# A change to a kernel

A Trainium2 kernel in Tile. Each change is traced through the code before it is run; then its result is given, and at the end why.

## The inputs

From the reference program:

~~~python
D_MODEL = 2048
BATCH = 1
SEQ = 512
DEPTH = 1
CTX_LEN = 256
GRID_W = 64
HEAD_DIM = 128
DA_HEADS = 8
DA_HALF = HEAD_DIM // 2
MLA_HEADS = 8
MLA_NOPE = 128
MLA_ROPE = 64
MLA_V = 128
Q_RANK = 384
KV_RANK = 256
ROPE_DIM = 64
ROPE_BASE = 10000.0
D_FF = 5632
CONV_W = 3
N_MOD = 6
EPS = 1e-6
Q_BLOCK = 128
DA_WIDTH = DA_HEADS * HEAD_DIM
MLA_WIDTH = MLA_HEADS * MLA_V
MIX_WIDTH = DA_WIDTH + MLA_WIDTH
MLA_QK = MLA_NOPE + MLA_ROPE
IN_WIDTH = 3 * DA_WIDTH + Q_RANK + KV_RANK + MLA_ROPE
DA_SCALE = 1.0 / math.sqrt(DA_HALF)
MLA_SCALE = 1.0 / math.sqrt(MLA_QK)
kernel_name = "hybrid_diffattn_mla_convffn_dit_layer"
_drawn_inputs = setup_inputs
def setup_inputs(seed: int = 0) -> dict:
    key = jax.random.key(seed)
    ks = jax.random.split(key, 24)
    f32 = jnp.float32
    def nrm(k, shape, fan_in, gain=1.0):
        return (gain * fan_in ** -0.5) * jax.random.normal(k, shape, f32)
    def gain(k, shape):
        return 1.0 + 0.05 * jax.random.normal(k, shape, f32)
    L = DEPTH
    return {
        "x": jax.random.normal(ks[0], (BATCH, SEQ, D_MODEL), f32),
        "c": jax.random.normal(ks[1], (BATCH, D_MODEL), f32),
        "ctx": jax.random.normal(ks[2], (BATCH, CTX_LEN, D_MODEL), f32),
        "c_ctx": jax.random.normal(ks[3], (D_MODEL,), f32),
        "w_ada": nrm(ks[4], (L, D_MODEL, N_MOD * D_MODEL), D_MODEL, 0.5),
        "b_ada": 0.02 * jax.random.normal(ks[5], (L, N_MOD * D_MODEL), f32),
        "norm1_w": gain(ks[6], (L, D_MODEL)),
        "w_in": nrm(ks[7], (L, D_MODEL, IN_WIDTH), D_MODEL),
        "q_norm_w": gain(ks[8], (L, Q_RANK)),
        "kv_norm_w": gain(ks[9], (L, KV_RANK)),
        "w_uq": nrm(ks[10], (L, Q_RANK, MLA_HEADS * MLA_QK), Q_RANK),
        "w_ukv": nrm(ks[11], (L, KV_RANK, MLA_HEADS * (MLA_NOPE + MLA_V)), KV_RANK),
        "lambda_q1": 0.1 * jax.random.normal(ks[12], (L, DA_HALF), f32),
        "lambda_k1": 0.1 * jax.random.normal(ks[13], (L, DA_HALF), f32),
        "lambda_q2": 0.1 * jax.random.normal(ks[14], (L, DA_HALF), f32),
        "lambda_k2": 0.1 * jax.random.normal(ks[15], (L, DA_HALF), f32),
        "subln_w": gain(ks[16], (L, HEAD_DIM)),
        "w_o": nrm(ks[17], (L, MIX_WIDTH, D_MODEL), MIX_WIDTH),
        "norm2_w": gain(ks[18], (L, D_MODEL)),
        "w_up": nrm(ks[19], (L, D_MODEL, 2 * D_FF), D_MODEL),
        "conv_w": nrm(ks[20], (L, CONV_W, D_FF), CONV_W),
        "conv_b": 0.02 * jax.random.normal(ks[21], (L, D_FF), f32),
        "w_down": nrm(ks[22], (L, D_FF, D_MODEL), D_FF),
        "final_w": gain(ks[23], (D_MODEL,)),
    }
def setup_inputs(seed=0):
    import zlib
    import numpy as np
    out = dict(_drawn_inputs(seed))
    spreads = {}
    factors = {'norm1_w': 8.0,
     'q_norm_w': 8.0,
     'kv_norm_w': 8.0,
     'w_uq': 3.329,
     'lambda_q1': 7.862,
     'lambda_k1': 3.184,
     'lambda_q2': 64.0,
     'lambda_k2': 7.039,
     'subln_w': 6.104,
     'norm2_w': 3.615,
     'conv_b': 8.0}
    for name, (base, spread) in spreads.items():
        noise = np.random.default_rng([zlib.crc32(name.encode()), seed]).standard_normal(out[name].shape)
        drawn = base * np.exp(spread * noise) if base else spread * noise
        out[name] = __import__('jax').numpy.asarray(drawn.astype(out[name].dtype))
    for name, factor in factors.items():
        out[name] = (out[name] * factor).astype(out[name].dtype)
    return out
~~~

## The kernel

This version passes the check below. Parts that the changes do not touch are left out, as marked.

~~~python
import math
from contextlib import ExitStack
import concourse.bass as bass
import concourse.tile as tile
from concourse import mybir
from concourse.masks import make_identity
from concourse._compat import with_exitstack
F32 = mybir.dt.float32
F32R = mybir.dt.float32r
BF16 = mybir.dt.bfloat16
AF = mybir.ActivationFunctionType
ALU = mybir.AluOpType
AX = mybir.AxisListType
PSUM = bass.MemoryType.PSUM
P = 128
D = 2048
KT = D // P
T = 512
C = 256
TT = T + C
GRID_W = 64
NH = 8
# ... lines 23 to 27 left out
DA_SCALE = 1.0 / math.sqrt(64)
MLA_SCALE = 1.0 / math.sqrt(192)
NKEY = TT // P
NQT = T // P
# ... lines 32 to 44 left out
def layer_kernel(ctx: ExitStack, tc: tile.TileContext, small, rope, c_row, cc_row, x_t, ctx_t, ada, ada_k,
                 w_g0, w_f, w_v, w_uqn, w_uqr, w_ukv, w_o, w_up0, w_up, w_dn, out_t):
    nc = tc.nc
    pe, ve, sc, gp = nc.tensor, nc.vector, nc.scalar, nc.gpsimd
    cst = ctx.enter_context(tc.tile_pool(name="cst", bufs=1))
    dram = ctx.enter_context(tc.tile_pool(name="dram", bufs=1, space=bass.MemoryType.DRAM))
    ps_s = tc.alloc_tile_pool(name="ps_s", bufs=2, space=PSUM)
    ps_b = tc.alloc_tile_pool(name="ps_b", bufs=4, space=PSUM)
    n = [0]
    def nm(s):
        n[0] += 1
        return f"{s}{n[0]}"
    def s_tile():
        return ps_s.tile([P, 1024], F32, tag="s", name=nm("s"))
    nb = [4]
    def b_tile(tag="b", bufs=None):
        return ps_b.tile([P, 512], F32, tag=tag, name=nm(tag), bufs=bufs or nb[0])
    def split(dst_h, dst_l, src, scale=None):
        if scale is None:
            sc.copy(dst_h, src)
            ve.tensor_tensor(dst_l, src, dst_h.bitcast(F32), op=ALU.subtract)
        else:
            sc.mul(dst_h, src, scale)
            ve.scalar_tensor_tensor(out=dst_l, in0=src, scalar=scale, in1=dst_h.bitcast(F32),
                                    op0=ALU.mult, op1=ALU.subtract)
    def wblock(src, cols=1024, pool=None):
        pool, full = (pool, cols) if pool else (wp, 1024)
        raw = pool.tile([P, full], F32, tag="wr", name=nm("wr"), bufs=3 if full == 1024 else 2)
        nc.sync.dma_start(raw[:, :cols], src)
        hi = pool.tile([P, full], F32R, tag="wh", name=nm("wh"), bufs=3)
        lo = pool.tile([P, full], F32R, tag="wl", name=nm("wl"), bufs=3)
        split(hi[:, :cols], lo[:, :cols], raw[:, :cols])
        return hi, lo
    def split_tiles(pool, tags, shape, bufs, src, scale=None):
        hl = [pool.tile(shape, F32R, tag=g, name=nm(g), bufs=bufs) for g in tags]
        split(hl[0], hl[1], src, scale)
        return hl
    def mm3(out, st, mv, start, stop, skip=False):
        kw = {"skip_group_check": True} if skip else {}
        pe.matmul(out, st[0], mv[0], start=start, stop=False, **kw)
        pe.matmul(out, st[0], mv[1], start=False, stop=False, **kw)
        pe.matmul(out, st[1], mv[0], start=False, stop=stop, **kw)
    sm = ctx.enter_context(tc.tile_pool(name="sm", bufs=1))
    sm.tile([P, 88], F32, name="edge")
    rim = ctx.enter_context(tc.tile_pool(name="rim", bufs=1, side="right"))
    rim.tile([P, 120], F32, name="rim")
    rp = tc.alloc_tile_pool(name="rp", bufs=1, side="right")
    ropet = rp.tile([P, 2, T], F32, name="ropet")
    smt = cst.tile([P, NSMALL], F32, name="smt")
    nc.sync.dma_start(smt, small)
    def col(name, j=0):
        o = OFF[name] + j
# ... lines 97 to 103 stand in the diff
    modx = cst.tile([P, 96], F32, name="modx")
    modc = cst.tile([P, 16], F32, name="modc")
    a1 = cst.tile([P, 2 * KT], F32, name="a1")
    b1 = cst.tile([P, KT], F32, name="b1")
    a2 = cst.tile([P, KT], F32, name="a2")
    neglam = cst.tile([P, 1], F32, name="neglam")
    subs = cst.tile([P, 1], F32, name="subs")
    silu_c = dram.tile([1, D], F32, name="silu_c")
    q0_d = dram.tile([2, P, T], F32, name="q0_d")
    cq_d = [dram.tile([2, P, T], F32, name=f"cq_d{i}") for i in range(3)]
    ckv_d = [dram.tile([2, P, TT], F32, name=f"ckv_d{i}") for i in range(2)]
    x1_d = [dram.tile([P, T], F32, name=f"x1_d{i}") for i in range(KT)]
    o_d = [dram.tile([P, T], F32, name=f"o_d{h}") for h in range(NH)]
    kr_d = dram.tile([2, P, TT], F32, name="kr_d")
    k_d = [dram.tile([2, P, TT], F32, name=f"k_d{h}") for h in range(NH)]
    v_d = [dram.tile([4, P, 2, NKEY, P], F32, name=f"v_d{i}") for i in range(2)]
    def apply_rope(out, ps, tmp):
        t2 = tmp()
        ve.tensor_tensor(out, ps, ropet[:, 0, :], op=ALU.mult)
        ve.stream_shuffle(t2, ps, mask=[i ^ 16 for i in range(32)])
        ve.tensor_tensor(t2, t2, ropet[:, 1, :], op=ALU.mult)
        ve.tensor_tensor(out, out, t2, op=ALU.add)
    def exp_ln_tables():
        tc.keep_in_program_order(sc.preload_act_table_set("natural_log_exp_and_others"))
    def rstd(out, ssq, dim, t1, t2):
        sc.activation(out, ssq, AF.Ln, bias=epst, scale=1.0 / dim)
        sc.activation(out, out, AF.Exp, scale=-0.5)
        ve.tensor_scalar(out=t1, in0=ssq, scalar1=1.0 / dim, scalar2=EPS, op0=ALU.mult, op1=ALU.add)
        ve.scalar_tensor_tensor(out=t2, in0=out, scalar=-0.5, in1=out, op0=ALU.mult, op1=ALU.mult)
        ve.tensor_tensor(t2, t2, t1, op=ALU.mult)
        ve.scalar_tensor_tensor(out=out, in0=t2, scalar=1.5, in1=out, op0=ALU.add, op1=ALU.mult)
    def gemv(pool, j, srcs, bufs=2):
        w = pool.tile([P, D], F32, tag="ada", name=nm("ada"), bufs=bufs)
        nc.sync.dma_start(w, ada[j])
        for i, (vec, dst) in enumerate(srcs):
# ... lines 139 to 141 left out
    ap_ = tc.alloc_tile_pool(name="ap", bufs=32, side="right")
    def a2k(dt=F32):
        return ap_.tile([P, 512], dt, tag="a2k", name=nm("a2k"))
# ... lines 145 to 147 left out
    st = tc.alloc_tile_pool(name="st", bufs=1, reuse_waits="tile")
# ... lines 149 to 156 left out
    ve.tensor_scalar(out=b1, in0=smt[:, OFF["b_ada"] + 16:OFF["b_ada"] + 32], scalar1=1.0, scalar2=None, op0=ALU.add)
# ... lines 158 to 166 left out
    def scales(u, ws=None):
        ws = ws or columns(u)
# ... lines 169 to 174 left out
        ws = []
# ... lines 176 to 181 left out
        ws = []
        for hf in range(2):
# ... lines 184 to 189 left out
        for hf, w in enumerate(ws):
# ... lines 191 to 194 left out
        ws = rows(kt)
        dst = [m[:, kt:kt + 1] for m in (modx, modc)]
# ... lines 197 to 200 left out
        wt = st.tile([P, KT, P], F32, tag="wt", name=nm("wt"), bufs=1)
# ... lines 202 to 209 left out
    with tc.manual_schedule(engines={mybir.EngineType.PE, mybir.EngineType.Activation, mybir.EngineType.DVE,
                                     mybir.EngineType.SP}):
# ... lines 212 to 214 left out
        for kt in range(KT):
# ... lines 216 to 233 left out
        for kt in range(KT):
# ... lines 235 to 248 left out
        for c0, c1 in ((0, T), (T, TT)):
# ... lines 250 to 272 left out
        ve.tensor_tensor_reduce(out=lt, in0=smt[:, o:o + 64], in1=smt[:, o + 64:o + 128], op0=ALU.mult,
                                op1=ALU.add, scale=1.0, scalar=0.0, accum_out=ls[:, i:i + 1])
    tc.keep_in_program_order(sc.activation(ls, ls, AF.Exp))
    ve.tensor_tensor(neglam, ls[:, 1:2], ls[:, 0:1], op=ALU.subtract)
    ve.tensor_scalar(out=neglam, in0=neglam, scalar1=-LAMBDA_INIT, scalar2=None, op0=ALU.add)
    ve.tensor_scalar(out=subs, in0=col("sub"), scalar1=1.0 - LAMBDA_INIT, scalar2=None, op0=ALU.mult)
    hx, hc = [], []
# ... lines 280 to 282 left out
    for kt in range(KT):
# ... lines 284 to 300 left out
        wh, wl = g0w[kt]
# ... lines 302 to 307 left out
    wp = ctx.enter_context(tc.tile_pool(name="wp", bufs=3, reuse_waits="tile"))
# ... lines 309 to 311 left out
    wready = []
# ... lines 313 to 322 left out
    kv = tc.alloc_tile_pool(name="kv", bufs=1, reuse_waits="tile")
    kvs = tc.alloc_tile_pool(name="kvs", bufs=2, reuse_waits="tile")
# ... lines 325 to 327 left out
    def next_gemv(pool, count):
        for _ in range(count):
            j = next(gv, None)
            if j is not None:
                gemv(pool, j, [(cb, modx)])
    lo, hi = slice(0, 64), slice(64, 128)
    def rtmp():
        return kv.tile([P, T], F32, tag="rt", name=nm("rt"), bufs=2)
# ... lines 336 to 338 left out
        kh, kl = (kvs.tile([P, TT], F32R, tag=g, name=nm(g)) for g in ("kh", "kl"))
# ... lines 340 to 345 left out
    def stacked_queries(pool, q, scale, bufs=2):
        qs = [pool.tile([P, T], F32R, tag=f"qs{i}", name=nm("qs"), bufs=bufs) for i in range(2)]
        for i, (r, o) in enumerate(((lo, hi), (hi, lo))):
            sc.mul(qs[i][r], q[r], scale)
            ve.scalar_tensor_tensor(out=qs[i][o], in0=q[r], scalar=scale, in1=qs[i][r].bitcast(F32),
                                    op0=ALU.mult, op1=ALU.subtract)
        return qs
# ... lines 353 to 361 left out
        t2 = kv.tile([P, TT], F32, tag="nq", name=nm("n2"), bufs=1)
# ... lines 363 to 365 left out
            hl = [kvs.tile([P, TT], F32R, tag=g, name=nm(g))[:, :width] for g in ("kh", "kl")]
            split(hl[0], hl[1], t)
            put(dst[i], hl)
    ckv = []
# ... lines 370 to 379 left out
    def feature(lat, ctxo):
        for hf in range(2):
            wh, wl = next_block()
            for j in range(8):
                kt = hf * 8 + j
                w = (wh[:, j * P:(j + 1) * P], wl[:, j * P:(j + 1) * P])
                mm3(lat, w, hx[kt], kt == 0, kt == KT - 1)
                if ctxo is not None:
                    mm3(ctxo, w, hc[kt], kt == 0, kt == KT - 1)
        ahead(2)
    latent_norm(ckv, TT, KVR, "kvn", ckv_d)
    for f in range(7):
        lat, co = b_tile(), s_tile()
# ... lines 393 to 395 left out
    cq = []
    for i in range(3):
        lat = b_tile()
# ... lines 399 to 403 left out
    latent_norm(cq, T, QR, "qn", cq_d)
    for half in range(2):
        s0, s1, b0, b1_ = s_tile(), s_tile(), b_tile(), b_tile()
        vo = [s0[:, :512], s0[:, 512:], s1[:, :512], s1[:, 512:], b0, b1_]
        for kb in range(8):
            wh, wl = next_block()
            for j in range(2):
                kt = kb * 2 + j
                w = (wh[:, j * 512:(j + 1) * 512], wl[:, j * 512:(j + 1) * 512])
                for t in range(NKEY):
                    src, o = (hx[kt], t * P) if t < 4 else (hc[kt], (t - 4) * P)
                    mm3(vo[t], (src[0][:, o:o + P], src[1][:, o:o + P]), w, kt == 0, kt == KT - 1)
            next_gemv(kv, 1 if (half * 8 + kb) % 3 else 2)
        ahead(2)
        for t in range(NKEY):
            for i, g in enumerate(split_tiles(kvs, ("kh", "kl"), [P, 4, P], 2, vo[t].rearrange("p (h d) -> p h d", h=4))):
                (nc.sync, gp)[half].dma_start(v_d[half][:, :, i, t].rearrange("h p d -> p h d"), g.bitcast(F32))
    kvs.release()
    kv.release()
# ... lines 423 to 592 stand in the diff
        else:
            q = pool.tile([P, T], F32, tag="sq", name=nm("sq"), bufs=2)[:, :x.shape[1]]
            sc.square(q, x)
            gp.tensor_tensor(out=ss, in0=ss, in1=q, op=ALU.add)
    for dt in range(KT):
        ve.scalar_tensor_tensor(out=a2[:, dt:dt + 1], in0=modx[:, 64 + dt:65 + dt], scalar=1.0,
                                in1=col("n2", dt), op0=ALU.add, op1=ALU.mult)
    db = sm.tile([P, 8], F32, name="db")
    ve.tensor_tensor(db, modx[:, 56:64], modx[:, 48:56], op=ALU.add)
    HT = T // 2
    h0, h1 = slice(0, HT), slice(HT, T)
    halves = (h0, h1)
    x1, ss = [], wo.tile([P, T], F32, name="ss")
    gv = iter([80 + i for i in range(16)])
    def residual(dt):
        xr = wo.tile([P, T], F32, tag="xr", name=nm("xr"), bufs=4)
# ... lines 609 to 630 stand in the diff
        for i in range(4):
            dt = g * 4 + i
            gated(dt, outs[i], residual(dt))
            gp.dma_start(x1_d[dt], x1[dt])
            add_square(wo, ss, x1[dt], dt == 0)
    KBS = [kb for j in range(4) for kb in (j, j + 4)]
    jobs = [("o", kb) for kb in range(8)] + [("n", kb) for kb in KBS] + [("u", b) for b in range(4)]
    for ft in range(3, NFT):
        for k in range(7):
            jobs.append(("p", ft, k))
            c, n_ = ft // FC, (ft % FC) * 7 + k
            if c and n_ in DOWN_AFTER:
                jobs.append(("d", c - 1, DOWN_AFTER.index(n_)))
    jobs += [("f", th, dp) for th in range(2) for dp in range(8)]
    last = len(jobs)
    sources = {"o": lambda kb: w_o[3, kb], "n": lambda kb: w_up0[kb], "u": lambda b: w_up[0, b % 2, b // 2],
               "d": lambda c, dp: w_dn[c, dp], "f": lambda th, dp: w_dn[NFC - 1, dp]}
    items_a, items_b = [], []
# ... lines 649 to 658 left out
    class Ring:
# ... lines 660 to 663 left out
        def pump(self):
            while self.n < len(self.items):
                if self.n >= self.bufs and self.left[self.items[self.n - self.bufs][0]]:
                    return
                key, src, uses = self.items[self.n]
# ... lines 669 to 677 left out
    hf, hx, t1, t2, t3, t4 = ([None] * KT for _ in range(6))
    spare, acts, live, sums_, ready = [], {}, {}, {}, {}
# ... lines 680 to 682 left out
        n_ = FEATURES.index(kt)
# ... lines 684 to 687 left out
        hx[kt] = (a2k(F32R), a2k(F32R, apb) if kt >= 8 else
                  mem["hp"].tile([P, T], F32R, tag="h12", name=nm("h12"), bufs=8))
    def normed(kt, c=slice(0, T)):
        ve.scalar_tensor_tensor(out=hf[kt][:, c], in0=x1[kt][:, c], scalar=a2[:, kt:kt + 1], in1=mem["r"][:, c],
                                op0=ALU.mult, op1=ALU.mult)
    def high(t, src, b=None):
# ... lines 694 to 697 left out
    def lower(t, src, b=None):
        hh, hl = t[:, h0].bitcast(F32), t[:, h1]
# ... lines 700 to 703 left out
    def parts(kt, f, cs=(0, 1)):
# ... lines 705 to 710 left out
        def first():
            t1[j] = a2k(F32R, apb)
            for t in (t3, t2, t4):
                t[j] = spare.pop(0) if spare else b2k(F32R)
            ve.tensor_tensor(d1, c[:, h1], a[:, h1], op=ALU.add)
        def second():
            ve.tensor_tensor(d3, a[:, h0], a[:, h1], op=ALU.subtract)
            high(t1[j], d1, b1_)
# ... lines 719 to 731 left out
        for _ in range(count):
            if queue:
                queue.pop(0)()
    def classical(out, kt, w, start, stop, cs=(0, 1)):
# ... lines 736 to 739 left out
        sc.activation(t, g, AF.Identity, scale=col("cw", NFT + ft), bias=col("cb", ft))
        return t
    def convolve(ft, g, t):
        ve.scalar_tensor_tensor(out=t[:, 1:], in0=g[:, :T - 1], scalar=col("cw", ft), in1=t[:, 1:],
                                op0=ALU.mult, op1=ALU.add)
        ve.scalar_tensor_tensor(out=t[:, :T - 1], in0=g[:, 1:], scalar=col("cw", 2 * NFT + ft), in1=t[:, :T - 1],
                                op0=ALU.mult, op1=ALU.add)
# ... lines 747 to 751 left out
        ve.tensor_tensor(t, t, u, op=ALU.mult)
        hl = [mem["ff"].tile([P, T], F32R, tag=g_, name=nm(g_), bufs=5) for g_ in ("ah", "al")]
# ... lines 754 to 756 left out
        ve.tensor_tensor(hl[1], t, hl[0].bitcast(F32), op=ALU.subtract)
# ... lines 758 to 763 left out
        ve.tensor_tensor(b, a, b, op=ALU.add)
# ... lines 765 to 794 left out
        key = ({1: "w21", 4: "w12", 5: "w22"}[k], ft)
# ... lines 796 to 806 left out
                hi, lo = ([wp.tile([P, 1024], F32R, tag=g, name=nm(g), bufs=3)] for g in ("wh", "wl"))
# ... lines 808 to 822 left out
    def last_projection(i):
        kb, w = jobs[i][1], [h[0] for h in ready[i][:2]]
# ... lines 825 to 831 left out
        outs, xr = live["o"], live["xr"]
# ... lines 833 to 836 left out
        def square(src, c=slice(0, T)):
            if c.start == 0:
                live["q"] = wo.tile([P, T], F32, tag="sq", name=nm("sq"), bufs=2)
            sc.square(live["q"][:, c], src[:, c])
            return live["q"]
# ... lines 842 to 853 left out
        po = s[:, :T]
        both(2)
        q1 = put(1)
        pe.matmul(po, ones32, ss, start=True, stop=False, skip_group_check=True)
        pe.matmul(po, ones32, live["q0"], start=False, stop=False, skip_group_check=True)
        both(3, (6,))
        pe.matmul(po, ones32, q1, start=False, stop=False, skip_group_check=True)
        both(3, (7,))
        q2 = put(2)
        pe.matmul(po, ones32, q2, start=False, stop=False, skip_group_check=True)
# ... lines 864 to 869 left out
        mem["ff"] = tc.alloc_tile_pool(name="ff", bufs=1, reuse_waits="tile")
        hp = mem["hp"] = tc.alloc_tile_pool(name="hp", bufs=1, side="right", reuse_waits="tile")
# ... lines 872 to 891 left out
        kb, n_ = jobs[i][1], KBS.index(jobs[i][1])
# ... lines 893 to 899 left out
        new = [KBS[n_ + 1] * 2 + j for j in range(2)] if n_ < 7 else []
        for kt in new:
# ... lines 902 to 906 left out
        for kt in new:
# ... lines 908 to 912 left out
    def third_tile(i):
# ... lines 914 to 919 left out
        if b == 1:
            mem["hp"].release()
            mem["mm"] = tc.alloc_tile_pool(name="mm", bufs=1, side="right", reuse_waits="tile")
# ... lines 923 to 1017 left out
        th, dp = jobs[i][1:]
        c, n_ = halves[th], i - (last - 16)
        outs = live.setdefault("f", {})
# ... lines 1021 to 1104 left out
    with tc.manual_schedule(engines={mybir.EngineType.PE, mybir.EngineType.Activation, mybir.EngineType.DVE,
# ... lines 1106 to 1112 left out
        for i, job in enumerate(jobs):
            if job == ("n", 0):
# ... lines 1115 to 1117 left out
                ps_b = tc.alloc_tile_pool(name="ps_m", bufs=3, space=PSUM, reuse_waits="tile")
# ... lines 1119 to 1196 left out
~~~

## The check

Each version is built for the chip and then run in the instruction-level simulator with its race detector on. The run must end, and the outputs must be finite and agree with the reference within bounds. A version can fail by a data race, a semaphore race, a deadlock, NaN or inf, wrong values, a read of memory that it has not written, or a refusal by the build. The simulator fills memory that was never written with NaN and refuses most reads of bytes that still belong to an earlier tile. Tile gives a tile its slot at its first write; tiles of one tag take their slots in the order in which the code first writes them, while other ready work may be reordered; a deadlock over slots is found when the kernel is built. The race detector takes semaphore waits and drains, with what follows from them, as order. Queue order serves between TensorE's matmuls and transposes, except in the row-tile case below; on another engine it does not order a compute instruction's write after an earlier compute instruction's read, whatever the distance. It also counts as data races, when nothing orders them, two engines on one PSUM bank and 32-partition quadrant, reads included; two matmuls from different row tiles of one tiling mode into one bank and quadrant; and two Pool instructions in which different Q7 cores both read or both write the same 16 partitions, the cores being counted from each operand's start partition. A wait on an engine's compute instruction covers its earlier compute instructions. Most reads of SBUF or PSUM bytes last written under another tensor's name are refused, padding included.

## Change 1, to the kernel above

~~~diff
--- before.py
+++ after.py
@@ -97,7 +97,8 @@
         return smt[:, o:o + 1]
     ident = cst.tile([P, P], F32, name="ident")
     make_identity(nc, ident)
-    ones32 = cst.tile([P, P], F32, name="ones32")
+    onesr = cst.tile([P, P], F32R, name="ones32")
+    ones32 = onesr.bitcast(F32)
     ve.memset(ones32, 1.0)
     epst = cst.tile([P, 1], F32, name="epst")
     ve.memset(epst, EPS)
@@ -423,170 +424,425 @@
     hcp.release()
     ps_b.release()
     ps_b = tc.alloc_tile_pool(name="ps_a", bufs=1, space=PSUM, reuse_waits="tile")
-    def scores_softmax(mms, pool, tag, bufs, l):
-        s = s_tile()
+    plan = []
+    def at(t, f, *a):
+        plan.append((t, len(plan), f, a))
+    live = {}
+    def fetch(key, src, cols=1024):
+        raw = wp.tile([P, 1024], F32, tag="wr", name=nm("wr"), bufs=3)
+        nc.sync.dma_start(raw[:, :cols], src)
+        live[key] = [raw[:, :cols]]
+    def high_part(key):
+        raw = live[key][0]
+        hi = wp.tile([P, 1024], F32R, tag="wh", name=nm("wh"), bufs=3)[:, :raw.shape[1]]
+        sc.copy(hi, raw)
+        live[key].append(hi)
+    def low_part(key):
+        raw, hi = live[key]
+        lo = wp.tile([P, 1024], F32R, tag="wl", name=nm("wl"), bufs=3)[:, :raw.shape[1]]
+        ve.tensor_tensor(lo, raw, hi.bitcast(F32), op=ALU.subtract)
+        live[key] = hi, lo
+    def block(t, key, src, cols=1024):
+        at(t - 12, fetch, key, src, cols)
+        at(t - 3.4, high_part, key)
+        at(t - 2.2, low_part, key)
+    def split_at(t, pools, tags, shape, bufs, src, keep, scale=None, width=0.6):
+        def first():
+            hl = [p.tile(shape, F32R, tag=g, name=nm(g), bufs=bufs) for p, g in zip(pools, tags)]
+            keep(hl)
+            first.hl = hl
+            if scale is None:
+                sc.copy(hl[0], src())
+            else:
+                sc.mul(hl[0], src(), scale)
+        def second():
+            hl = first.hl
+            if scale is None:
+                ve.tensor_tensor(hl[1], src(), hl[0].bitcast(F32), op=ALU.subtract)
+            else:
+                ve.scalar_tensor_tensor(out=hl[1], in0=src(), scalar=scale, in1=hl[0].bitcast(F32), op0=ALU.mult,
+                                        op1=ALU.subtract)
+        at(t, first)
+        at(t + width, second)
+    def score(key, mms):
+        s = live[key] = s_tile()
+        mms = mms()
         for c0, c1 in ((0, T), (T, TT)):
             for i, (a, b) in enumerate(mms):
                 pe.matmul(s[:, c0:c1], a, b[:, c0:c1], start=i == 0, stop=i == len(mms) - 1)
-        m = sm.tile([P, 1], F32, tag="m", name=nm("m"), bufs=4)
-        ve.tensor_reduce(out=m, in_=s[:, :TT], axis=AX.X, op=ALU.max, negate=True)
-        p = pool.tile([P, TT], F32, tag=tag, name=nm(tag), bufs=bufs)
-        sc.activation(p, s[:, :TT], AF.Exp, bias=m, accum_out=l)
-        return p
-    def weighted_values(pool, ws, v, dst, last=False):
-        po = b_tile("po", 1)
+    def peak(key):
+        m = live[key, "m"] = sm.tile([P, 1], F32, tag="m", name=nm("m"), bufs=4)
+        ve.tensor_reduce(out=m, in_=live[key][:, :TT], axis=AX.X, op=ALU.max, negate=True)
+    def exponent(key, tag, bufs, l):
+        p = live[key, "p"] = dp.tile([P, TT], F32, tag=tag, name=nm(tag), bufs=bufs)
+        sc.activation(p, live[key][:, :TT], AF.Exp, bias=live[key, "m"], accum_out=l())
+    def softmax(t, key, mms, tag, bufs, l, tall):
+        at(t, score, key, mms)
+        at(t + tall + 0.1, peak, key)
+        at(t + tall + 1.2, exponent, key, tag, bufs, l)
+        return t + tall + 2.4
+    def turn(h, kt):
+        pt = live["pt", h] = b_tile("pt", 1)
+        for qt in range(NQT):
+            pe.transpose(pt[:, qt * P:(qt + 1) * P], live["w", h, qt][:, kt * P:(kt + 1) * P], ident)
+    def values(h, kt):
+        if kt == 0:
+            live["po", h] = b_tile("po", 1)
+        mm3(live["po", h], live["v", h](kt), live["wt", h, kt], kt == 0, kt == NKEY - 1)
+    def weighted_values(t, h, step, dst, done=None):
         for kt in range(NKEY):
-            pt = b_tile("f", 2) if last and kt % 3 else b_tile("pt", 1)
-            for qt in range(NQT):
-                pe.transpose(pt[:, qt * P:(qt + 1) * P], ws[qt][:, kt * P:(kt + 1) * P], ident)
-            wth, wtl = split_tiles(pool, ("wth", "wtl"), [P, T], 2, pt)
-            mm3(po, v(kt), (wth, wtl), kt == 0, kt == NKEY - 1)
-        sc.copy(dst, po)
+            t0 = t + step * kt
+            at(t0, turn, h, kt)
+            split_at(t0 + 0.55, (dp, dp), ("wth", "wtl"), [P, T], 2, lambda: live["pt", h],
+                     lambda hl, kt=kt: live.__setitem__(("wt", h, kt), hl), width=0.7)
+            at(t0 + step - 0.2, values, h, kt)
+        def out():
+            o = dst()
+            sc.copy(o, live["po", h])
+            if done:
+                done(o)
+        at(t + step * NKEY + 0.6, out)
+    dp = tc.alloc_tile_pool(name="dp", bufs=1, reuse_waits="tile")
     da = tc.alloc_tile_pool(name="da", bufs=1, reuse_waits="tile")
+    vals = lambda g: dp.tile([P, TT], F32R, tag=g, name=nm(g), bufs=2)
+    head_tile = lambda g: dp.tile([P, TT], F32, tag=g, name=nm(g), bufs=2)
+    SPANS = [17, 23.2, 23.2, 23.2, 23.2, 23.2, 23.2, 19] + [21, 22.8, 21, 22.8, 21, 22.8, 21, 16]
+    BASE = [sum(SPANS[:i]) for i in range(17)]
     klz = [da.tile([P, 2, TT], F32R, name=nm("klz")) for _ in range(2)]
     for t in klz:
         for i, r in enumerate((hi, lo)):
             gp.memset(t[r, i].bitcast(F32), 0.0)
-    def da_rtmp():
-        return da.tile([P, T], F32, tag="rt", name=nm("rt"), bufs=2)
-    def da_queries(h):
-        if h == 0:
-            qs = [da.tile([P, T], F32R, tag=f"qs{i}", name=nm("qs"), bufs=2) for i in range(2)]
-            for i in range(2):
-                nc.sync.dma_start(qs[i].bitcast(F32), q0_d[i])
-            return qs
-        lat = b_tile("f", 2)
-        feature(lat, None)
-        q = da_rtmp()
-        apply_rope(q, lat, da_rtmp)
-        return stacked_queries(da, q, DA_SCALE)
-    def da_head(h, qs):
+    def first_queries():
+        qs = live["q", 0] = [da.tile([P, T], F32R, tag=f"qs{i}", name=nm("qs"), bufs=2) for i in range(2)]
+        for i in range(2):
+            nc.sync.dma_start(qs[i].bitcast(F32), q0_d[i])
+    def load_keys(h):
         ks = da.tile([P, 2, TT], F32R, tag="ks", name=nm("ks"), bufs=2)
         kl = klz[h % 2]
         for i, r in enumerate((lo, hi)):
             nc.sync.dma_start(ks[r].bitcast(F32), k_d[h][0].rearrange("(i p) n -> p i n", i=2))
             nc.sync.dma_start(kl[r, i].bitcast(F32), k_d[h][1][r])
-        v = da.tile([P, 2, NKEY, P], F32R, tag="v", name=nm("v"), bufs=2)
-        nc.sync.dma_start(v.bitcast(F32), v_d[h // 4][h % 4])
-        ws = []
+        live["k", h] = ks, kl
+    def load_values(h):
+        hl = [vals(g) for g in ("vh", "vl")]
+        for i in range(2):
+            nc.sync.dma_start(hl[i].bitcast(F32), v_d[h // 4][h % 4][:, i].rearrange("p k d -> p (k d)"))
+        live["v", h] = lambda kt: [g[:, kt * P:(kt + 1) * P] for g in hl]
+    def da_feature(h, kt):
+        if kt == 0:
+            live["f", h] = b_tile("f", 2)
+        wh, wl = live["wf", h, kt // 8]
+        o = kt % 8 * P
+        mm3(live["f", h], (wh[:, o:o + P], wl[:, o:o + P]), hx[kt], kt == 0, kt == KT - 1)
+    def turned(t, src, tmp, keep):
+        def first():
+            first.q, first.t = tmp(), tmp()
+            ve.tensor_tensor(first.q, src(), ropet[:, 0, :], op=ALU.mult)
+            ve.stream_shuffle(first.t, src(), mask=[i ^ 16 for i in range(32)])
+        def second():
+            ve.tensor_tensor(first.t, first.t, ropet[:, 1, :], op=ALU.mult)
+            ve.tensor_tensor(first.q, first.q, first.t, op=ALU.add)
+            keep(first.q)
+        at(t, first)
+        at(t + 1.5, second)
+    def stacked_at(t, key, q, tile_, scale):
+        def top(i, r):
+            live.setdefault(key, []).append(tile_(i))
+            sc.mul(live[key][i][r], live[q][r], scale)
+        def bottom(i, r, o):
+            qs = live[key][i]
+            ve.scalar_tensor_tensor(out=qs[o], in0=live[q][r], scalar=scale, in1=qs[r].bitcast(F32), op0=ALU.mult,
+                                    op1=ALU.subtract)
+        for i, (r, o) in enumerate(((lo, hi), (hi, lo))):
+            at(t + 0.7 * i, top, i, r)
+            at(t + 0.7 * i + 0.8, bottom, i, r, o)
+    def da_tile(tag):
+        return da.tile([P, T], F32, tag=tag, name=nm(tag), bufs=2)
+    def da_norm(h, qt):
+        rl = live["rl", h, qt] = sm.tile([P, 2], F32, tag="rl", name=nm("rl"), bufs=4)
+        ve.reciprocal(rl, live["l", h, qt])
+    def da_second(h, qt):
+        p = live[("s", h, qt, 1), "p"]
+        gp.tensor_scalar(out=p, in0=p, scalar1=live["rl", h, qt][:, 1:2], scalar2=neglam, op0=ALU.mult, op1=ALU.mult)
+    def da_first(h, qt):
+        p = live[("s", h, qt, 0), "p"]
+        sc.mul(p, p, live["rl", h, qt][:, 0:1])
+    def da_sum(h, qt):
+        p, p1 = (live[("s", h, qt, i), "p"] for i in range(2))
+        gp.tensor_tensor(out=p, in0=p, in1=p1, op=ALU.add)
+        live["w", h, qt] = p
+    def da_mms(h, qt, i):
+        (ks, kl), q, c = live["k", h], live["q", h][i], slice(qt * P, qt * P + P)
+        return [(q[:, c], ks[:, i]), (q[:, c], kl[:, i])]
+    def da_sums(h, qt, i):
+        if i == 0:
+            live["l", h, qt] = sm.tile([P, 2], F32, tag="l", name=nm("l"), bufs=4)
+        return live["l", h, qt][:, i:i + 1]
+    FIRST = -9.0
+    at(FIRST, first_queries)
+    at(FIRST, load_keys, 0)
+    for hf in range(2):
+        live["wf", 1, hf] = wready.pop(0)
+    for h in range(NH):
+        b, step = BASE[h], SPANS[h] / 8
         for qt in range(NQT):
-            c = slice(qt * P, (qt + 1) * P)
-            l = sm.tile([P, 2], F32, tag="l", name=nm("l"), bufs=4)
-            ps = [scores_softmax([(qs[i][:, c], ks[:, i]), (qs[i][:, c], kl[:, i])], da, f"p{i}", (8, 3)[i],
-                                 l[:, i:i + 1]) for i in range(2)]
-            rl = sm.tile([P, 2], F32, tag="rl", name=nm("rl"), bufs=4)
-            ve.reciprocal(rl, l)
-            gp.tensor_scalar(out=ps[1], in0=ps[1], scalar1=rl[:, 1:2], scalar2=neglam, op0=ALU.mult, op1=ALU.mult)
-            ve.scalar_tensor_tensor(out=ps[0], in0=ps[0], scalar=rl[:, 0:1], in1=ps[1], op0=ALU.mult, op1=ALU.add)
-            ws.append(ps[0])
-        o = da.tile([P, T], F32, tag="o", name=nm("o"), bufs=2)
-        weighted_values(da, ws, lambda kt: (v[:, 0, kt], v[:, 1, kt]), o)
-        nc.sync.dma_start(o_d[h], o)
+            for i in range(2):
+                t = softmax(b + (2 * qt + i) * step, ("s", h, qt, i), lambda h=h, qt=qt, i=i: da_mms(h, qt, i),
+                            f"p{i}", (8, 3)[i], lambda h=h, qt=qt, i=i: da_sums(h, qt, i), 0.7)
+            at(t, da_norm, h, qt)
+            at(t + 0.2, da_second, h, qt)
+            at(t + 0.2, da_first, h, qt)
+            at(t + 1.5, da_sum, h, qt)
+        at(b + 2, load_values, h)
+        if h + 1 < NH:
+            at(b + 1, load_keys, h + 1)
+            f0, pace = (FIRST, 0.75) if h == 0 else (b - 6, (SPANS[h] - 0.3) / 16)
+            if h:
+                for hf in range(2):
+                    block(f0 + 8 * hf * pace, ("wf", h + 1, hf), w_f[7 + h, hf])
+            for kt in range(KT):
+                at(f0 + pace * kt, da_feature, h + 1, kt)
+            t = f0 + pace * KT
+            turned(t, lambda h=h: live["f", h + 1], lambda: da_tile("rt"),
+                   lambda q, h=h: live.__setitem__(("qr", h + 1), q))
+            stacked_at(t + 3, ("q", h + 1), ("qr", h + 1), lambda i: da.tile([P, T], F32R, tag=f"qs{i}", name=nm("qs"),
+                                                                             bufs=2), DA_SCALE)
+        weighted_values(BASE[h + 1] + 4.8, h, 3.05 if h < 7 else 2.7, lambda: dp.tile([P, T], F32, tag="o", name=nm("o"), bufs=2),
+                        lambda o, h=h: nc.sync.dma_start(o_d[h], o))
+    pools = {}
+    def open_latents():
+        ap_.release()
+        mc = pools["mc"] = tc.alloc_tile_pool(name="mc", bufs=1, side="right", reuse_waits="tile")
+        ma = pools["ma"] = tc.alloc_tile_pool(name="ma", bufs=1, side="right", reuse_waits="tile")
+        def latents(src, width):
+            hl = [mc.tile([P, width], F32R, name=nm("cn")) for _ in range(2)]
+            for i in range(2):
+                nc.sync.dma_start(hl[i].bitcast(F32), src[i])
+            return hl
+        live["cq"] = [latents(d, T) for d in cq_d]
+        live["ckv"] = [latents(d, TT) for d in ckv_d]
+        krh, krlz = live["kr"] = ma.tile([P, TT], F32R, name="krh"), ma.tile([P, 2, TT], F32R, name="krlz")
+        nc.sync.dma_start(krh.bitcast(F32), kr_d[0])
+        for i, (r, z) in enumerate(((lo, hi), (hi, lo))):
+            gp.memset(krlz[z, i].bitcast(F32), 0.0)
+            nc.sync.dma_start(krlz[r, i].bitcast(F32), kr_d[1][r])
+    def ma_tile(tag, width=T, bufs=2, dt=F32R):
+        return pools["ma"].tile([P, width], dt, tag=tag, name=nm(tag), bufs=bufs)
+    def latent_split(t, src, tags, keep, width, scale=None, c=None):
+        def first():
+            hl = keep(lambda: [ma_tile(g, TT if c else T) for g in tags])
+            first.hl = [g[:, c] for g in hl] if c else hl
+            if scale is None:
+                sc.copy(first.hl[0], src())
+            else:
+                sc.mul(first.hl[0], src(), scale)
+        def second():
+            h_, l_ = first.hl
+            if scale is None:
+                ve.tensor_tensor(l_, src(), h_.bitcast(F32), op=ALU.subtract)
+            else:
+                ve.scalar_tensor_tensor(out=l_, in0=src(), scalar=scale, in1=h_.bitcast(F32), op0=ALU.mult,
+                                        op1=ALU.subtract)
+        at(t, first)
+        at(t + width, second)
+    def query_tile(key, w, o, first):
+        po = live[key] = b_tile("f", 2)
+        for j in range(3):
+            mm3(po, [g[:, o + j * P:o + j * P + P] for g in live[w]], live["cq"][j], j == 0, j == 2)
+    def key_tile(key, w, o, c0, c1):
+        po = live[key] = b_tile("f", 2)[:, :c1 - c0]
+        for j in range(2):
+            mm3(po, [g[:, o + j * P:o + j * P + P] for g in live[w]], [g[:, c0:c1] for g in live["ckv"][j]], j == 0,
+                j == 1)
+    def value_tile(p, t):
+        po = live["vf", p, t] = b_tile("f", 2)[:, :256]
+        for j in range(2):
+            o = 512 + j * 256
+            mm3(po, [g[:, t * P:(t + 1) * P] for g in live["ckv"][j]], [g[:, o:o + 256] for g in live["kw", p]], j == 0,
+                j == 1)
+    def rotary_queries(t, p):
+        at(t, query_tile, ("rf", p), ("rw", p), 0, True)
+        turned(t + 2.2, lambda: live["rf", p], lambda: ma_tile("rt", bufs=3, dt=F32),
+               lambda q: live.__setitem__(("qr", "m", p), q))
+        stacked_at(t + 5.2, ("qs", p), ("qr", "m", p), lambda i: ma_tile(f"ms{i}"), MLA_SCALE)
+    def head_queries(t, h):
+        p, i = h // 2, h % 2
+        at(t, query_tile, ("nf", h), ("qw", p), i * 384, True)
+        latent_split(t + 2.2, lambda: live["nf", h], ("qnh", "qnl"),
+                     lambda new: live.setdefault(("qn", h), new()), 0.7, MLA_SCALE)
+    def head_keys(t, h):
+        p, i = h // 2, h % 2
+        def keep(new):
+            if ("kn", h) not in live:
+                live["kn", h] = new()
+            return live["kn", h]
+        for t_, c0, c1, w in ((t, 0, T, 0.7), (t + 2.4, T, TT, 0.45)):
+            at(t_, key_tile, ("kf", h, c0), ("kw", p), i * 256, c0, c1)
+            latent_split(t_ + (1.5 if c0 == 0 else 0.85), lambda c0=c0: live["kf", h, c0], ("knh", "knl"), keep, w,
+                         None, slice(c0, c1))
+    def head_values(t, p, kts):
+        def first(kt):
+            if kt % 3 == 0:
+                live["mv", p, kt // 3] = [vals(g) for g in ("vh", "vl")]
+            live["mvs", p, kt] = [g[:, kt % 3 * 256:kt % 3 * 256 + 256] for g in live["mv", p, kt // 3]]
+            sc.copy(live["mvs", p, kt][0], live["vf", p, kt])
+        def second(kt):
+            h_, l_ = live["mvs", p, kt]
+            ve.tensor_tensor(l_, live["vf", p, kt], h_.bitcast(F32), op=ALU.subtract)
+        for n_, kt in enumerate(kts):
+            t_ = t + 2.5 * n_
+            at(t_, value_tile, p, kt)
+            at(t_ + 0.85, first, kt)
+            at(t_ + 1.3, second, kt)
+    def mla_mms(h, qt):
+        c, i = slice(qt * P, qt * P + P), h % 2
+        (qh, ql), (kh, kl), qs, (krh, krlz) = live["qn", h], live["kn", h], live["qs", h // 2], live["kr"]
+        return [(qh[:, c], kh), (qh[:, c], kl), (ql[:, c], kh), (qs[i][:, c], krh), (qs[i][:, c], krlz[:, i])]
+    def mla_sums(h, qt):
+        l = live["ml", h, qt] = sm.tile([P, 1], F32, tag="ml", name=nm("ml"), bufs=4)
+        return l
+    def mla_norm(h, qt):
+        l, p = live["ml", h, qt], live[("ms", h, qt), "p"]
+        ve.reciprocal(l, l)
+        ve.tensor_scalar(out=p, in0=p, scalar1=l, scalar2=None, op0=ALU.mult)
+        live["w", 8 + h, qt] = p
+    oraw = [None] * 16
+    def open_outputs():
+        da.release()
+        pools["mq"] = tc.alloc_tile_pool(name="mq", bufs=1, reuse_waits="tile")
+    def raw_tile(i):
+        oraw[i] = pools["mq"].tile([P, T], F32, tag="or", name=nm("or"), bufs=16)
+        return oraw[i]
+    def sub_norm(t, h):
+        def tile_(g, dt=F32):
+            t_ = live["sub", g] = pools["mq"].tile([P, T], dt, tag=g, name=nm(g), bufs=1)
+            return t_
+        def load():
+            nc.sync.dma_start(raw_tile(h), o_d[h])
+        def square():
+            sc.square(tile_("sq"), oraw[h])
+        def high_():
+            live["sub", "hi"] = tile_("sr", F32R)
+            sc.copy(live["sub", "hi"], live["sub", "sq"])
+        def low_():
+            live["sub", "lo"] = tile_("s2", F32R)
+            gp.tensor_tensor(out=live["sub", "lo"], in0=live["sub", "sq"], in1=live["sub", "hi"].bitcast(F32),
+                             op=ALU.subtract)
+        def total():
+            po = live["sub", "po"] = b_tile("f", 2)
+            for i, g in enumerate(("hi", "lo")):
+                pe.matmul(po, onesr, live["sub", g], start=i == 0, stop=i == 1)
+        def root():
+            po, s1, rs = live["sub", "po"], tile_("sq"), tile_("sr")
+            sc.activation(rs, po, AF.Ln, bias=epst, scale=1.0 / P)
+            sc.activation(s1, po, AF.Identity, bias=epst, scale=1.0 / P)
+        def power():
+            rs, s1, t2 = live["sub", "sr"], live["sub", "sq"], tile_("s2")
+            sc.activation(rs, rs, AF.Exp, scale=-0.5)
+            sc.mul(oraw[h], oraw[h], subs)
+            gp.tensor_tensor(out=t2, in0=rs, in1=rs, op=ALU.mult)
+            gp.tensor_tensor(out=t2, in0=t2, in1=s1, op=ALU.mult)
+            gp.tensor_scalar(out=t2, in0=t2, scalar1=-0.5, scalar2=1.5, op0=ALU.mult, op1=ALU.add)
+            gp.tensor_tensor(out=rs, in0=rs, in1=t2, op=ALU.mult)
+            gp.tensor_tensor(out=oraw[h], in0=oraw[h], in1=rs, op=ALU.mult)
+        at(t, load)
+        at(t + 3.5, square)
+        at(t + 4.3, high_)
+        at(t + 5, low_)
+        at(t + 8, total)
+        at(t + 8.8, root)
+        at(t + 10.3, power)
+    at(BASE[7] - 4.5, open_latents)
+    at(BASE[8] + 6.5, open_outputs)
+    for p in range(NH // 2):
+        b = BASE[7 + 2 * p]
+        f = 7 if p else 3.5
+        block(b + f, ("rw", p), w_uqr[p], 384)
+        block(b + f + 3, ("qw", p), w_uqn[p], 768)
+        block(b + f + 6, ("kw", p), w_ukv[p])
+        rotary_queries(b + f, p)
+        head_queries(b + f + 3, 2 * p)
+        head_keys(b + f + 6, 2 * p)
+        b = BASE[8 + 2 * p]
+        head_queries(b + 1, 2 * p + 1)
+        head_keys(b + 4, 2 * p + 1)
+        head_values(b + 11.2, p, range(3))
+        head_values(BASE[9 + 2 * p] + 0.6, p, range(3, 6))
     for h in range(NH):
-        da_head(h, da_queries(h))
-    ap_.release()
-    mc = tc.alloc_tile_pool(name="mc", bufs=1, side="right", reuse_waits="tile")
-    def latents(src, width):
-        hl = [mc.tile([P, width], F32R, name=nm("cn")) for _ in range(2)]
-        for i in range(2):
-            nc.sync.dma_start(hl[i].bitcast(F32), src[i])
-        return hl
-    cqn = [latents(d, T) for d in cq_d]
-    ckvn = [latents(d, TT) for d in ckv_d]
-    ma = tc.alloc_tile_pool(name="ma", bufs=1, side="right", reuse_waits="tile")
-    def latent_pair(pr):
-        pool = mb if pr % 2 else ma
-        wh, wl = wblock(w_uqr[pr], 384)
-        po = b_tile("f", 2)
-        for j in range(3):
-            mm3(po, (wh[:, j * P:(j + 1) * P], wl[:, j * P:(j + 1) * P]), cqn[j], j == 0, j == 2)
-        qr = ma.tile([P, T], F32, tag="qr", name=nm("qr"), bufs=1)
-        apply_rope(qr, po, lambda: ma.tile([P, T], F32, tag="rt", name=nm("rt"), bufs=2))
-        qs = stacked_queries(pool, qr, MLA_SCALE, 1)
-        qn, kn, vs = [], [], []
-        qw = wblock(w_uqn[pr], 768)
-        kw = wblock(w_ukv[pr])
-        def queries_keys(i):
-            po = b_tile("f", 2)
-            for j in range(3):
-                o = i * 384 + j * P
-                mm3(po, [w[:, o:o + P] for w in qw], cqn[j], j == 0, j == 2)
-            qn.append(split_tiles(ma, ("qnh", "qnl"), [P, T], 2, po, MLA_SCALE))
-            t = [ma.tile([P, TT], F32R, tag=g, name=nm(g), bufs=2) for g in ("knh", "knl")]
-            for c0, c1 in ((0, T), (T, TT)):
-                po = b_tile("f", 2)[:, :c1 - c0]
-                for j in range(2):
-                    o = i * 256 + j * P
-                    mm3(po, [w[:, o:o + P] for w in kw], [c[:, c0:c1] for c in ckvn[j]], j == 0, j == 1)
-                split(t[0][:, c0:c1], t[1][:, c0:c1], po)
-            kn.append(t)
-        queries_keys(0)
-        for t in range(NKEY):
-            po = b_tile("f", 2)[:, :256]
-            for j in range(2):
-                o = 512 + j * 256
-                mm3(po, [c[:, t * P:(t + 1) * P] for c in ckvn[j]], [w[:, o:o + 256] for w in kw], j == 0, j == 1)
-            vs.append(split_tiles(pool, ("mvh", "mvl"), [P, 256], 6, po))
-        queries_keys(1)
-        return qs, qn, kn, vs
-    mb = None
-    nxt = latent_pair(0)
-    da.release()
+        b, step = BASE[8 + h], SPANS[8 + h] / 4
+        for qt in range(NQT):
+            t = softmax(b + qt * step, ("ms", h, qt), lambda h=h, qt=qt: mla_mms(h, qt), "p0", 8,
+                        lambda h=h, qt=qt: mla_sums(h, qt), 1.75)
+            at(t, mla_norm, h, qt)
+        at(b, live.__setitem__, ("v", 8 + h),
+           lambda kt, h=h: [g[:, h % 2 * P:h % 2 * P + P] for g in live["mvs", h // 2, kt]])
+        last_ = h == NH - 1
+        weighted_values(BASE[9 + h] + (2.0 if last_ else 1.0), 8 + h, 2.8 if last_ else 2.5 if h == 6 else 3.3,
+                        lambda h=h: raw_tile(8 + h))
+        sub_norm(b + 7, h)
+    wtiles = iter([(g, kb) for g in range(3) for kb in range(8)])
+    osp = []
+    def wo_fetch():
+        nxt = next(wtiles, None)
+        if nxt:
+            fetch(("wo",) + nxt, w_o[nxt])
+    def open_projection():
+        for g in ("ma", "mc"):
+            pools[g].release()
+        rp.release()
+        for g in ("apa", "apb"):
+            pools[g] = tc.alloc_tile_pool(name=g, bufs=16, side="right", reuse_waits="tile")
+        live["wo"] = [s[:, o:o + 512] for s in (s_tile(), s_tile()) for o in (0, 512)]
+    def a2k(dt=F32, pool=None):
+        return (pool or pools["apa"]).tile([P, 512], dt, tag="a2k", name=nm("a2k"))
+    def whole_split(t, h):
+        def first():
+            osp.append((a2k(F32R), a2k(F32R, pools["apb"])))
+            sc.copy(osp[h][0], oraw[h])
+        def second():
+            ve.tensor_tensor(osp[h][1], oraw[h], osp[h][0].bitcast(F32), op=ALU.subtract)
+        at(t, first)
+        at(t + 0.7, second)
+    def project(outs, i, kt, w):
+        o = (kt % 2) * 512 + i * P
+        mm3(outs[i], (w[0][:, o:o + P], w[1][:, o:o + P]), osp[kt], kt == 0, kt == 15)
+    def project_at(kb, j, i):
+        project(live["wo"], i, kb * 2 + j, live["wo", 0, kb])
+    tw = BASE[15] + 14.8
+    at(tw - 2.4, open_projection)
+    for kb in range(8):
+        t = tw + 8 * 0.9 * kb
+        at(t - 14, wo_fetch)
+        at(t - 3.4, high_part, ("wo", 0, kb))
+        at(t - 2.2, low_part, ("wo", 0, kb))
+        for j in range(2):
+            whole_split(max(t + 3.6 * j - 3, tw - 2.2 + j), 2 * kb + j)
+            for i in range(4):
+                order = (i * 2 + j) if kb == 7 else (j * 4 + i)
+                at(t + 0.9 * order, project_at, kb, j, i)
+    t = tw + 8 * 0.9 * 8
+    for n_ in range(2):
+        at(t - 14 + 7.2 * n_, wo_fetch)
+    at(t - 3.4, high_part, ("wo", 1, 0))
+    at(t - 2.2, low_part, ("wo", 1, 0))
+    def run_plan():
+        for _, _, f, a in sorted(plan, key=lambda x: x[:2]):
+            f(*a)
+    with tc.manual_schedule(engines={mybir.EngineType.PE, mybir.EngineType.Activation, mybir.EngineType.DVE,
+                                     mybir.EngineType.SP, mybir.EngineType.Pool}):
+        run_plan()
+    pools["mq"].release()
+    dp.release()
+    apa, apb = pools["apa"], pools["apb"]
+    ps_b.release()
+    ps_b = tc.alloc_tile_pool(name="ps_c", bufs=4, space=PSUM, reuse_waits="tile")
     bp = tc.alloc_tile_pool(name="bp", bufs=16, reuse_waits="tile")
     def b2k(dt=F32):
         return bp.tile([P, 512], dt, tag="b2k", name=nm("b2k"))
-    oraw = [None] * 16
-    mb = tc.alloc_tile_pool(name="mb", bufs=1, side="right", reuse_waits="tile")
-    krh, krlz = mb.tile([P, TT], F32R, name="krh"), mb.tile([P, 2, TT], F32R, name="krlz")
-    nc.sync.dma_start(krh.bitcast(F32), kr_d[0])
-    for i, (r, z) in enumerate(((lo, hi), (hi, lo))):
-        gp.memset(krlz[z, i].bitcast(F32), 0.0)
-        nc.sync.dma_start(krlz[r, i].bitcast(F32), kr_d[1][r])
-    def sub_norm(h):
-        q, rs, t2 = (mb.tile([P, T], F32, tag=g, name=nm(g), bufs=1) for g in ("sq", "sr", "s2"))
-        oraw[h] = b2k()
-        nc.sync.dma_start(oraw[h], o_d[h])
-        sc.square(q, oraw[h])
-        po = b_tile("f", 2)
-        pe.matmul(po, ones32, q, start=True, stop=True)
-        rstd(rs, po, P, mb.tile([P, T], F32, tag="sq", name=nm("s1"), bufs=1), t2)
-        ve.scalar_tensor_tensor(out=oraw[h], in0=oraw[h], scalar=subs, in1=rs, op0=ALU.mult, op1=ALU.mult)
-    for h in range(NH):
-        i = h % 2
-        if i == 0:
-            qs, qn, kn, vs = nxt
-        ws = []
-        for qt in range(NQT):
-            c = slice(qt * P, (qt + 1) * P)
-            l = sm.tile([P, 1], F32, tag="ml", name=nm("ml"), bufs=4)
-            p = scores_softmax([(qn[i][0][:, c], kn[i][0]), (qn[i][0][:, c], kn[i][1]), (qn[i][1][:, c], kn[i][0]),
-                                (qs[i][:, c], krh), (qs[i][:, c], krlz[:, i])], mb, "w", 8, l)
-            ve.reciprocal(l, l)
-            ve.tensor_scalar(out=p, in0=p, scalar1=l, scalar2=None, op0=ALU.mult)
-            ws.append(p)
-        if i == 0 and h + 2 < NH:
-            nxt = latent_pair(h // 2 + 1)
-        sub_norm(h)
-        oraw[8 + h] = b2k()
-        weighted_values(mb, ws, lambda kt: [v[:, i * P:(i + 1) * P] for v in vs[kt]], oraw[8 + h], h == NH - 1)
-    mb.release()
-    ma.release()
-    mc.release()
-    rp.release()
-    ps_b.release()
-    ps_b = tc.alloc_tile_pool(name="ps_c", bufs=4, space=PSUM, reuse_waits="tile")
     tp = tc.alloc_tile_pool(name="tp", bufs=8, reuse_waits="tile")
-    apa, apb = (tc.alloc_tile_pool(name=n_, bufs=16, side="right", reuse_waits="tile") for n_ in ("apa", "apb"))
-    def a2k(dt=F32, pool=apa):
-        return pool.tile([P, 512], dt, tag="a2k", name=nm("a2k"))
     wo = tc.alloc_tile_pool(name="wo", bufs=1, reuse_waits="tile")
     cb = wo.tile([P, D], F32, name="cb2")
     nc.sync.dma_start(cb, silu_c.to_broadcast([P, D]))
-    osp = []
-    for h in range(16):
-        hl = a2k(F32R), a2k(F32R, apb)
-        split(hl[0], hl[1], oraw[h])
-        osp.append(hl)
     def add_square(pool, ss, x, first):
         if first:
             sc.square(ss, x)
@@ -609,22 +865,26 @@
         nc.sync.dma_start(xr, x_t[dt])
         x1.append(b2k())
         return xr
-    def project(outs, i, kt, w):
-        o = (kt % 2) * 512 + i * P
-        mm3(outs[i], (w[0][:, o:o + P], w[1][:, o:o + P]), osp[kt], kt == 0, kt == 15)
     def gated(dt, po, xr, c=slice(0, T)):
         ve.scalar_tensor_tensor(out=x1[dt][:, c], in0=po[:, c], scalar=modx[:, 32 + dt:33 + dt], in1=xr[:, c],
                                 op0=ALU.mult, op1=ALU.add)
     for g in range(3):
         if g % 2:
             outs = [b_tile() for _ in range(4)]
-        else:
+        elif g:
             s0, s1 = s_tile(), s_tile()
             outs = [s0[:, :512], s0[:, 512:], s1[:, :512], s1[:, 512:]]
-        for kb in range(8):
-            if g:
-                next_gemv(wo, 1)
-            w = wblock(w_o[g, kb])
+        else:
+            outs = live["wo"]
+        for kb in range(8 if g else 0):
+            next_gemv(wo, 1)
+            if ("wo", g, kb) not in live:
+                w = wblock(w_o[g, kb])
+            else:
+                if len(live["wo", g, kb]) == 1:
+                    high_part(("wo", g, kb))
+                    low_part(("wo", g, kb))
+                w = live["wo", g, kb]
             order = [(j, i) for j in range(2) for i in range(4)]
             for j, i in sorted(order, key=lambda t: t[1]) if kb == 7 else order:
                 project(outs, i, kb * 2 + j, w)
~~~

### Trace

1. The hunks, in order.
- Hunk 1: `ones32` becomes an F32 view of the new F32R tile `onesr`.
- Hunk 2a: a timed `plan`, sorted by `run_plan` under `manual_schedule`; weight blocks in `wp` (`wr`, `wh`, `wl`, 3 slots each).
- Hunk 2b: softmax and value helpers; PSUM tags `s` (2), `pt` (1), `po` (1), `f` (2); new pool `dp`.
- Hunk 2c: the differential heads, pool `da`; two steps move to ScalarE and Pool.
- Hunk 2d: the latent heads, pools `mc`, `ma`, `mq`; a new `sub_norm`.
- Hunk 2e: output projection group 0 enters the plan (`osp`, `apa`, `apb`, `live["wo"]`).
- Hunk 3: the `g` loop skips the matmuls of group 0 and uses prefetched blocks.

Times below are plan keys, which fix program order. B7, B8 and so on stand for `BASE[7]`, `BASE[8]`; B8 = B7+19, B9 = B8+21, B16 = B15+16.

2. Hunk 1. Who writes `onesr` before `total` reads it? `ve.memset(ones32, 1.0)` covers all 128×128 elements of that tile through the view.

3. PSUM. `s` takes 2×2 banks and `pt`, `po`, `f` take 1+1+2, so 8 of 8. `pt` is written at t0, read at t0+0.55 and t0+1.25, and rewritten at t0+step with step ≥ 2.5. The tightest `po` case is head 6: copied out at B7+23.7, while head 7 first writes at B8+4.8+2.5 = B7+26.3. The busiest `f` stretch, from B9: key tile written 13, last read 15.2; `total` written 15, read 15.8; second key tile written 15.4, into the slot freed at 15.2. Two slots suffice. The Pool operands in hunk 2 (`p`, `sq`, `sr`, `s2`, `oraw`, `rl`, `neglam`, `klz`, `krlz`) are all SBUF tiles.

4. Differential heads. Is a slot wanted before its last reader is issued?
- `p0` (8): head 6's last `turn` is at B7+20.05; latent head 0's first `exponent` is at B8+2.95 = B7+21.95.
- `vh`/`vl` (2): head 5's last `values` is at B6+22.9; `load_values` 7 is at B6+25.2.
- `ks`, `klz`: `load_keys` h+1 at b+1 follows head h−1's last score at b−step.
- Queries for head h+1 finish at b+21.4, below 23.2; for h=0 at 7.5, below 17.
- The last `da_sum` is at `BASE[h+1]`−step+4.6, ahead of the first `turn` at +4.8.

Each writer follows the readers. The block order behind `wready` and `w_f[7 + h, hf]` is in lines left out.

5. Pool releases. `ap_.release()` at B7−4.5 follows the last `da_feature` at B6+15.47 = B7−7.73. `da.release()` at B8+6.5 follows head 7's last score at B7+16.6. `ma` and `mc` go at B15+12.4, after the last score at B15+12. The first `sub_norm` load is at B8+7, after `mq` opens.

6. Latent heads. `kw` of pair p is last read at `BASE[9+2p]`+5.6, and the third new `wh` write comes at +9.6. The value tile for pair 1, kt 0–2, is written at B10+12.05; head 1's kt=2 read of the old one is at B10+10.7. The tile for kt 3–5 is written at B10+22.45, against a last read at B10+20.6. Queries and keys for head 0 are complete at B7+13.2, before B8. No slot cycle arises here.

7. `sub_norm`. `sq` is written at 3.5 and read at 4.3 and 5; `sr` and `s2` are read by `total` at 8; the second tiles of those tags are first written at 8.8 and 10.3. The arithmetic is `rs·(1.5 − 0.5·rs²·s1)` with `s1 = po/P + eps`, the step that `rstd` makes, then the product with `subs`. `o_d[7]` is stored at B8+21.6 and loaded at B15+7.

8. SBUF peak, B8+6.5 to B15+12.4, in KiB: `wp` 36, `dp` 24+9+8+12+4 = 57, `mq` 32+6 = 38, `mc` 24, `ma` 3+6+8+12+6+8 = 43, `rp` 4. That is 202 KiB = 206,848 bytes. The printed small tiles, at 32-byte padding, add 1,824 (`cst`) + 352 + 480 + 512 + 32 = 3,200, giving 210,048. The Trainium skill, "SBUF — State Buffer", gives about 208 KiB usable, 212,992 bytes. That leaves about 2,800 bytes for `smt` and any small tiles in the lines left out; `NSMALL` is left out, so the total cannot be finished.

9. The projection. `live["wo"][0]` is first written at tw = B15+14.8, in the `s` slot of qt=2, read out at B15+10.95; `live["wo"][2]` is written at B15+16.6, after the qt=3 read at B15+14.95. `oraw[15]` is written at B16+2+16.8+0.6 = B15+35.4, well before its split at tw+51.

Are both halves of `osp[kt]` written before `project` reads them? The lines are `whole_split(max(t + 3.6 * j - 3, tw - 2.2 + j), 2 * kb + j)`, with `at(t + 0.7, second)` writing `osp[h][1]`, and `at(t + 0.9 * order, project_at, kb, j, i)`.
- kb=0: j=0 is split at tw−2.2 and tw−1.5, read at tw. j=1 is split at tw+0.6 and tw+1.3, first read at order 4, tw+3.6.
- kb=3: j=0 at t−3 and t−2.3, read at t; j=1 at t+0.6 and t+1.3, read at t+3.6.
- kb=7: `order = (i * 2 + j)`. j=0 is written by t−2.3. For j=1, i=0 the order is 1, so `project_at(7, 1, 0)` stands at t+0.9. `first` for h=15 stands at t+0.6 and `second` at t+1.3.

The sorted plan therefore issues `sc.copy(osp[15][0], oraw[15])`, then the `mm3` with kt=15, then `ve.tensor_tensor(osp[h][1], …)`. The second matmul of `mm3`, `pe.matmul(out, st[0], mv[1], …)`, reads `osp[15][1]`. At that point in program order nothing has written this `apb` tile, so the read has no producer to wait on, and the subtract is a write after that read. The space of `apb` was given up by `ma`, and earlier by `ap_`, so its bytes are not written under this tile's name. The readers at i=1, 2, 3 (t+2.7 onward) come after the write; only output tile 0 is hit.

10. Hunk 3. Blocks (1,0) and (1,1) are prefetched; (1,0) holds two entries and is used directly, and (1,1) holds one and is split in the loop. `next_gemv` runs 8+8 = 16 times, matching `gv`. `live` is rebound only after this loop.

11. Weighing. The read of `osp[15][1]` in step 9 follows from the sort keys and occurs on every schedule. The space margin of step 8 rests on an unseen constant and is only a possible earlier refusal. How the builder treats a tile read before its first write, the Trainium skill does not say. The forecast is that the build completes and the simulator stops at that matmul, on a read of bytes that the tile has not written.

Verdict before the run: it reads memory that it has not written, or goes out of bounds (chance of passing: 4 in 100).

### Result

The version read memory that it had not written, or went out of bounds.

~~~text
RuntimeError: Attempt to read data for sbuf tensor a2k1638_8128 (id: 1349) accessed memory that's potentially conflicting with
  - rt1290_6670 (line 630, id: 1089)
~~~

## Trying a fix

Step 9 found it: `a2k1638` fits the unwritten `osp[15][1]` in `apb`, and `rt1290` fits an `rt` tile of the released `ma`, still last writer of those bytes. The repair must place `second` for h=15 before key t+0.9; kb=7 alone needs it, so output order stays.

~~~diff
--- before.py
+++ after.py
@@ -817,5 +817,5 @@
         at(t - 2.2, low_part, ("wo", 0, kb))
         for j in range(2):
-            whole_split(max(t + 3.6 * j - 3, tw - 2.2 + j), 2 * kb + j)
+            whole_split(max(t + (0.9 if kb == 7 else 3.6) * j - 3, tw - 2.2 + j), 2 * kb + j)
             for i in range(4):
                 order = (i * 2 + j) if kb == 7 else (j * 4 + i)
~~~

For kb=7, j=1 the halves are now written at t-2.1 and t-1.4, before the read at t+0.9. `oraw[15]` is ready at tw+20.6, ahead of the copy at tw+48.3. The split order stays h=14, then h=15, and the 16 slots of `apa` and `apb` each serve one tile, so no slot or space count changes. The build had already passed; the remaining risk is a fault in the unsimulated tail or a race hidden until now. Chance of passing: 80 in 100.

The patched version passed the check.

The pass confirms that writing both halves of h=15 ahead of their first reader cures the fault (the patched version was not run on a chip). It adds no excess order and gives up no part of the change; the split merely comes earlier. The forecast's "each serve one tile" holds within the plan alone: `t1[j] = a2k(F32R, apb)` takes more tiles from `apb` later.

## Why change 1 failed

The rule that decides the case is the check's: most reads of bytes last written under another tensor's name are refused, and this matmul's read was. Tile can give a read no wait on a write that stands later in program order.

The original kernel used the same kb=7 order, but its `for h in range(16)` loop split every `osp` before any `project`.

A chip would likely be harmed too (not run): no write of `osp[15][1]` precedes the read in program order, so stale bytes can enter the sum of output tile 0.

The trace in hindsight. Step 9 decided it, by setting the keys t+0.6, t+0.9 and t+1.3 for kb=7, j=1 side by side; those keys hold.

Step 4 rested on left-out lines for the block order behind `wready`, and step 8 on the unprinted `NSMALL`; both said so. The result settles step 8's doubt, since the kernel fitted and was built. It also settles step 11's doubt, since the builder let the early read through and the simulator stopped it.

To carry over. When a change schedules producers and consumers by numeric sort keys and one loop trip uses a different consumer order, compute the keys of that trip separately. Every part of a split operand, the later low half included, must be written earlier in the sorted plan than its first reader; at equal keys the entry added first comes first.
